# A change to a kernel

A Trainium2 kernel in Tile for eight cores. Each change is traced through the code before it is run; then its result is given, and at the end why.

## The inputs

From the reference program:

~~~python
D_MODEL = 1024
BATCH = 1
SEQ = 256
DEPTH = 1
HEAD_DIM = 128
H_DELTA = D_MODEL // HEAD_DIM
DK_DELTA = HEAD_DIM
DV_DELTA = HEAD_DIM
CONV_WIDTH = 4
CHUNK = 64
H_DIFF = D_MODEL // HEAD_DIM
DH_DIFF = HEAD_DIM // 2
DV_DIFF = HEAD_DIM
Q_BLOCK = 128
N_BUCKETS = 32
MAX_DISTANCE = 128
N_EXPERTS = 32
TOP_K = 4
D_FF = D_MODEL
SWIGLU_LIMIT = 7.0
SWIGLU_ALPHA = 1.702
EXPERT_BLOCK = 256
EPS = 1e-6
W_DELTA_QK = H_DELTA * DK_DELTA
W_DELTA_V = H_DELTA * DV_DELTA
W_DIFF_QK = H_DIFF * 2 * DH_DIFF
W_DIFF_V = H_DIFF * DV_DIFF
CONV_CH = 2 * W_DELTA_QK + W_DELTA_V
IN_SPLITS = (W_DELTA_QK, W_DELTA_QK, W_DELTA_V, W_DELTA_V, H_DELTA, H_DELTA,
             W_DIFF_QK, W_DIFF_QK, W_DIFF_V, D_MODEL, D_MODEL)
D_IN = sum(IN_SPLITS)
kernel_name = 'hybrid_gdn_diffattn_moe_block'
_drawn_inputs = setup_float32
def setup_float32(seed: int = 0) -> dict:
    key = jax.random.key(0)
    ks = jax.random.split(key, 24)
    def nrm(k, shape, scale):
        return scale * jax.random.normal(k, shape, jnp.float32)
    dt = jnp.exp(jax.random.uniform(ks[5], (DEPTH, H_DELTA), jnp.float32, math.log(1e-3), math.log(1e-1)))
    return {
        'x': nrm(ks[0], (BATCH, SEQ, D_MODEL), 1.0),
        'g_mix': 1.0 + nrm(ks[1], (DEPTH, D_MODEL), 0.02),
        'w_in': nrm(ks[2], (DEPTH, D_MODEL, D_IN), D_MODEL ** -0.5),
        'b_gate': nrm(ks[3], (DEPTH, 2, D_MODEL), 0.1),
        'conv_w': nrm(ks[4], (DEPTH, CONV_WIDTH, CONV_CH), CONV_WIDTH ** -0.5),
        'a_log': jnp.log(jax.random.uniform(ks[6], (DEPTH, H_DELTA), jnp.float32, 1.0, 16.0)),
        'dt_bias': dt + jnp.log(-jnp.expm1(-dt)),
        'g_delta_out': 1.0 + nrm(ks[7], (DEPTH, DV_DELTA), 0.02),
        'q_norm': 1.0 + nrm(ks[8], (DEPTH, DH_DIFF), 0.02),
        'k_norm': 1.0 + nrm(ks[9], (DEPTH, DH_DIFF), 0.02),
        'lambda_q1': nrm(ks[10], (DEPTH, DH_DIFF), 0.1),
        'lambda_k1': nrm(ks[11], (DEPTH, DH_DIFF), 0.1),
        'lambda_q2': nrm(ks[12], (DEPTH, DH_DIFF), 0.1),
        'lambda_k2': nrm(ks[13], (DEPTH, DH_DIFF), 0.1),
        'g_subln': 1.0 + nrm(ks[14], (DEPTH, DV_DIFF), 0.02),
        'rel_bias': nrm(ks[15], (N_BUCKETS, H_DIFF), 0.5),
        'w_o': nrm(ks[16], (DEPTH, D_MODEL, D_MODEL), D_MODEL ** -0.5),
        'g_ffn': 1.0 + nrm(ks[17], (DEPTH, D_MODEL), 0.02),
        'w_router': nrm(ks[18], (DEPTH, D_MODEL, N_EXPERTS), D_MODEL ** -0.5),
        'b_router': nrm(ks[19], (DEPTH, N_EXPERTS), 0.01),
        'w_up': nrm(ks[20], (DEPTH, N_EXPERTS, D_MODEL, 2 * D_FF), D_MODEL ** -0.5),
        'b_up': nrm(ks[21], (DEPTH, N_EXPERTS, 2 * D_FF), 0.02),
        'w_down': nrm(ks[22], (DEPTH, N_EXPERTS, D_FF, D_MODEL), D_FF ** -0.5),
        'b_down': nrm(ks[23], (DEPTH, N_EXPERTS, D_MODEL), 0.02),
    }
def setup_float32(seed=0):
    import zlib
    import numpy as np
    out = dict(_drawn_inputs(seed))
    spreads = {}
    factors = {'lambda_q1': 5.385, 'b_up': 5.65, 'b_down': 6.483, 'g_delta_out': 3.145}
    for name, (base, spread) in spreads.items():
        noise = np.random.default_rng([zlib.crc32(name.encode()), seed]).standard_normal(out[name].shape)
        drawn = base * np.exp(spread * noise) if base else spread * noise
        out[name] = __import__('jax').numpy.asarray(drawn.astype(out[name].dtype))
    for name, factor in factors.items():
        out[name] = (out[name] * factor).astype(out[name].dtype)
    return out
def setup_inputs():
    return {k: jnp.asarray(v).astype(jnp.bfloat16) for k, v in setup_float32(0).items()}
~~~

## The kernel

This version passes the check below. Parts that the changes do not touch are left out, as marked.

~~~python
from contextlib import ExitStack
import numpy as np
import ml_dtypes
import concourse.bass as bass
from concourse import mybir
BF = mybir.dt.bfloat16
HF = mybir.dt.float16
F32 = mybir.dt.float32
A = mybir.AluOpType
ACT = mybir.ActivationFunctionType
AX = mybir.AxisListType
ET = mybir.EngineType
EPS = 1e-6
ALL = [list(range(8))]
CAP = 64
def input_shard_spec():
    a = ("core_a", "core_b", "hbm")
    return {
# ... lines 19 to 25 left out
        "rel_bias": (None, a),
    }
def _pack(cols):
    off, o = {}, 0
    for k, v in cols.items():
# ... lines 31 to 33 left out
def _consts():
# ... lines 35 to 37 left out
    keep["ones"] = np.ones((128, 128))
# ... lines 39 to 42 left out
    keep["iota"] = np.broadcast_to(np.arange(1, CAP + 1)[None, :], (128, CAP))
# ... lines 44 to 46 left out
    for n, s in enumerate([1, 2, 4, 8, 16, 32, 64]):
# ... lines 48 to 52 left out
    oh = np.zeros((32, 384), np.float32)
    for m in range(256):
        oh[bucket[255 - m], m] = 1
    s4 = np.zeros((4, 2, 4, CAP), np.float32)
    for k in range(4):
        s4[k, 0, k, :] = 1
        s4[k, 1, k, :] = 2
    bf = ml_dtypes.bfloat16
    return _pack(keep), _pack(mixc), oh.astype(bf), s4.reshape(4, 8 * CAP).astype(bf), np.eye(128).astype(np.float16)
def kernel(tc, ins, outs):
    nc = tc.nc
    V, S, T, G, SP = nc.vector, nc.scalar, nc.tensor, nc.gpsimd, nc.sync
    out = outs[0]
    (ck, koff), (cm, moff), coh, cs4, cid = _consts()
    h_k = nc.inline_tensor(ck, name="cst_k")
    h_m = nc.inline_tensor(cm, name="cst_m")
    h_oh = nc.inline_tensor(coh, name="cst_oh")
    h_s4 = nc.inline_tensor(cs4, name="cst_s4")
    h_id = nc.inline_tensor(cid, name="cst_id")
    pid = nc.partition_id()
    def dep(a, b):
        tc.add_manual_dep(
            a.ins, b.ins.name,
            mybir.DependencyInfo(mybir.DependencyClass.Sync, mybir.DependencyReason.DATA), reason="order")
    with ExitStack() as st:
        cp = st.enter_context(tc.sbuf_pool(name="cp", bufs=1))
        wp = st.enter_context(tc.sbuf_pool(name="wp", bufs=28))
        cur = [cp]
        ps = st.enter_context(tc.psum_pool(name="ps", bufs=1))
        def sb(shape, dt, name, tag=None, bufs=None):
            return cur[0].tile(shape, dt, name=name, tag=tag or name, bufs=bufs)
        def big(shape, dt, name):
            return wp.tile(shape, dt, name=name, tag="w")
        def bank(shape, dt, name, tag="b", bufs=8):
            return ps.tile(shape, dt, name=name, tag=tag, bufs=bufs)
        CK = sb([128, ck.shape[1]], HF, "CK")
        ident = sb([128, 128], HF, "ident")
        identb = sb([128, 128], BF, "identb")
        xo = sb([32, 1024], BF, "xo")
        bup = sb([4, 2048], BF, "bup")
        bdn = sb([4, 1024], BF, "bdn")
        s4 = sb([4, 8, CAP], BF, "s4")
        rowT = sb([128, 40], F32, "rowT")
# ... lines 96 to 99 left out
        hrow = hrowf[:].bitcast(BF)
        wrg = sb([128, 8, 32], F32, "wrg")
        br = sb([32, 32], BF, "br")
        mst = ExitStack()
        cur[0] = mst.enter_context(tc.sbuf_pool(name="mx", bufs=1))
        def ckc(n):
            a, b = koff[n]
            return CK[:, a:b]
        CM = sb([128, cm.shape[1]], HF, "CM")
        def cc(n):
            a, b = moff[n]
# ... lines 111 to 117 stand in the diff
        w3 = ins["w_in"][0].rearrange("(k p) c -> p k c", p=128)
        wba = sb([128, 8, 16], BF, "wba")
        cw = ins["conv_w"][0]
        chain = []
        def load_wi(i):
            d = SP.dma_start(out=wi[i], in_=w3[:, :, bass.ds(pid * 128 + offs[i], 128)])
# ... lines 124 to 173 stand in the diff
            src = ins["w_up"][0, e].rearrange("(h k p) c -> h p k c", p=128, k=4)
            for pr in range(2):
                for kh in range(2):
                    for b in range(2):
                        c = pr * 2 + b
                        w = wp.tile([128, 4, 512], BF, name=f"wu{e}_{c}_{kh}", tag="w")
                        d = SP.dma_start(out=w[:], in_=src[kh][:, :, c * 512:(c + 1) * 512])
                        dep(d, chain[-3])
                        chain.append(d)
                        wu[e][c][kh] = w
            for c in range(4):
                w = wp.tile([128, 2, 1024], BF, name=f"wd{e}_{c}", tag="w")
                d = SP.dma_start(out=w[:], in_=ins["w_down"][0, e, c * 256:(c + 1) * 256, :].rearrange("(k p) c -> p k c", p=128))
                dep(d, chain[-3])
                chain.append(d)
                wd[e][c] = w
        bulk(0)
# ... lines 191 to 197 stand in the diff
        qkg = sb([128, 2], F32, "qkg")
        hT = sb([128, 8, 256], HF, "hT", tag="x4", bufs=2)
# ... lines 200 to 202 left out
        rsb = sb([128, 256], F32, "rsb")
        jk = sb([128, 1024], BF, "jk", tag="f2", bufs=3)
        G1 = sb([128, 256], F32, "G1")
        G2 = sb([128, 256], F32, "G2")
        def sig(e):
            S.activation(e, e, ACT.Exp, scale=-1.0)
            S.activation(e, e, ACT.Ln, bias=1.0)
            S.activation(e, e, ACT.Exp, scale=-1.0)
        def rsq(dst, src, scale):
            S.activation(dst, src, ACT.Ln, bias=epsT[:, 0:1], scale=scale)
            S.activation(dst, dst, ACT.Exp, scale=-0.5)
        def proj(dst, i, ks=range(8)):
            for k in ks:
                T.matmul(dst, lhsT=wi[i][:, k, :], rhs=hT[:, k, :], start=(k == 0), stop=(k == 7))
        sh = {}
        idf = sb([128, 128], F32, "idf")
        def conv(g):
            pc = bank([128, 256], F32, f"pc{g}")
            for j in range(4):
                T.matmul(pc[:], lhsT=dg[:, g * 4 + j, :], rhs=xpad[:, g, j:j + 256], start=(j == 0), stop=(j == 3))
            return pc
# ... lines 224 to 256 stand in the diff
            T.matmul(pkq[:, 0:2, :], lhsT=kn[:, 0:128], rhs=qn[:], start=True, stop=True)
            T.matmul(pkq[:, 2, :], lhsT=kn[:, 128:256], rhs=qn[:, 128:256], start=True, stop=True)
            yield
# ... lines 260 to 266 stand in the diff
            V.tensor_tensor(xpad[:, 2, 3:259], pj[:], rsb[:], A.mult)
            pc = conv(2)
            yield
# ... lines 270 to 281 stand in the diff
            for t in range(2):
                T.transpose(out=pv[:, t, :], in_=sv[:, t * 128:(t + 1) * 128], identity=ident[:])
            T.transpose(out=pv[:, 2, :], in_=sh["AT"][:, 1, :], identity=ident[:])
            yield
# ... lines 286 to 297 stand in the diff
            T.transpose(out=pr[:, 0:8], in_=rows[:], identity=identb[0:8, 0:8])
            V.tensor_copy(rowT[:, 0:8], pr[:, 0:8])
            pT = [bank([128, 4, 256], BF, f"pT{kk}") for kk in range(2)]
            for t in range(2):
                for k in range(8):
                    T.transpose(out=pT[k // 4][:, k % 4, t * 128:(t + 1) * 128], in_=x_sb[:, t, k * 128:(k + 1) * 128], identity=identb[:])
            for t in range(2):
                S.activation(jk[:], x_sb[:, t, :], ACT.Square, accum_out=ss[:, t:t + 1])
            for k in range(8):
                gk = rowT[:, k:k + 1]
                if k not in (3, 6):
                    V.tensor_scalar(hT[:, k, :], pT[k // 4][:, k % 4, :], gk, None, A.mult)
                else:
                    S.activation(hT[:, k, :], pT[k // 4][:, k % 4, :], ACT.Copy, scale=gk)
# ... lines 312 to 314 left out
            pj = bank([128, 256], F32, "pjk")
            proj(pj[:], 0)
# ... lines 317 to 343 stand in the diff
            sh["kn"] = kn_t
            kn = kn_t
# ... lines 346 to 351 stand in the diff
            ATm = sb([128, 7, 2, 128], HF, "ATm")
            for n in range(2):
                V.tensor_tensor(ATm[:, n], AT[:, 0:3:2, :], cc(f"m{n}").unsqueeze(1).to_broadcast([128, 2, 128]), A.mult)
            for n in range(3, 7):
                G.tensor_tensor(ATm[:, n], AT[:, 0:3:2, :], cc(f"m{n}").unsqueeze(1).to_broadcast([128, 2, 128]), A.mult)
            TTc, Tc = [None, None], [None, None]
            def ev(c, dst, src):
                if c == 0:
                    V.tensor_copy(dst, src)
                else:
                    S.copy(dst, src)
            for c in range(2):
                pP = bank([128, 128], F32, f"pP0{c}")
                T.matmul(pP[:], lhsT=ident[:], rhs=ident[:], start=True, stop=False)
                T.matmul(pP[:], lhsT=ATm[:, 0, c, :], rhs=ident[:], start=False, stop=True)
                TTc[c] = sb([128, 128], HF, f"TT0{c}", tag=f"TT{c}", bufs=2)
                V.tensor_tensor(TTc[c][:], ident[:], ATm[:, 0, c, :], A.add)
                Tc[c] = sb([128, 128], HF, f"T0{c}", tag=f"T{c}", bufs=2)
                ev(c, Tc[c][:], pP[:])
            V.tensor_tensor(ATm[:, 2], AT[:, 0:3:2, :], cc("m2").unsqueeze(1).to_broadcast([128, 2, 128]), A.mult)
            sh["AT"] = AT
            for n in range(1, 7):
                IP = [None, None]
                for c in range(2):
                    pP = bank([128, 128], F32, f"pP{n}{c}")
                    T.matmul(pP[:], lhsT=ident[:], rhs=ident[:], start=True, stop=False)
                    T.matmul(pP[:], lhsT=ATm[:, n, c, :], rhs=Tc[c][:], start=False, stop=True)
                    IP[c] = sb([128, 128], HF, f"IP{n}{c}", tag=f"IP{c}", bufs=2)
                    ev(c, IP[c][:], pP[:])
                yield
                for c in range(2):
                    p2 = bank([128, 2, 128], F32, f"pT{n}{c}")
                    if n < 6:
                        T.matmul(p2[:, 0, :], lhsT=TTc[c][:], rhs=IP[c][:], start=True, stop=True)
                        Tc[c] = sb([128, 128], HF, f"T{n}{c}", tag=f"T{c}", bufs=2)
                    T.matmul(p2[:, 1, :], lhsT=IP[c][:], rhs=TTc[c][:], start=True, stop=True)
                    TTc[c] = sb([128, 128], HF, f"TT{n}{c}", tag=f"TT{c}", bufs=2)
# ... lines 389 to 392 left out
            v2, nA, QKT = sh["v2"], sh["nA"], sh["QKT"]
            ww = sb([128, 2, 128], HF, "ww")
            BT = sb([128, 128], HF, "BT")
# ... lines 396 to 398 left out
            S.copy(BT[:], pw1[:, 1, :])
# ... lines 400 to 409 left out
            so = sb([128, 256], BF, "so")
            S.activation(so[:], po[:], ACT.Square)
            og1 = sb([128, 256], F32, "og1")
# ... lines 413 to 419 stand in the diff
            V.tensor_tensor(og1[:], og1[:], rno[:], A.mult)
            mixT = sb([128, 256], HF, "mixT")
            V.tensor_tensor(mixT[:], og1[:], sh["od"][:], A.add)
            part = sb([128, 2, 1024], HF, "part", tag="x4", bufs=2)
            for t in range(2):
                for h in range(2):
                    px = bank([128, 512], F32, f"px{t}{h}")
                    T.matmul(px[:], lhsT=mixT[:, t * 128:(t + 1) * 128], rhs=wo[:, h * 512:(h + 1) * 512], start=True, stop=True)
                    if h == 0:
                        V.tensor_copy(part[:, t, h * 512:(h + 1) * 512], px[:])
                    else:
                        S.copy(part[:, t, h * 512:(h + 1) * 512], px[:])
            sh["part"] = part
        def decay():
            V.tensor_copy(trif[:, 0:128], cc("tri"))
            pba = bank([128, 2, 16], F32, "pba")
# ... lines 436 to 441 stand in the diff
            beta = sb([128, 2], F32, "beta")
            av = sb([128, 2], F32, "av")
# ... lines 444 to 447 left out
            V.tensor_copy(adf[:], adt[:])
            V.tensor_scalar(av[:], ba[:, :, 1], adf[:, 1:2], None, A.add)
            V.tensor_scalar(beta[:], ba[:, :, 0], -40.0, None, A.max)
            S.activation(ab[:], av[:], ACT.Abs)
            S.activation(ab[:], ab[:], ACT.Exp, scale=-1.0)
            S.activation(ea[:], adf[:, 0:1], ACT.Exp)
            S.activation(ab[:], ab[:], ACT.Ln, bias=1.0)
            V.scalar_tensor_tensor(gg[:], av[:], 0.0, ab[:], A.max, A.add)
            V.tensor_scalar(gg[:], gg[:], ea[:, 0:1], -1.0, A.mult, A.mult)
# ... lines 457 to 470 stand in the diff
            sh["E"] = E
            V.tensor_scalar(E[:, 0:2, :].rearrange("p a b -> p (a b)"), pg[:, 0:256], gcc[:, 0:1], 0.0, A.subtract, A.min)
            V.tensor_scalar(E[:, 2, :], pg[:, 128:256], gcc[:, 1:2], 0.0, A.subtract, A.min)
            S.activation(E[:], E[:], ACT.Exp)
            yield
            V.scalar_tensor_tensor(E[:, 0, :], E[:, 0, :], beta[:, 0:1], cc("tri"), A.mult, A.mult)
# ... lines 477 to 483 stand in the diff
            V.tensor_copy(fb[:], pf[:])
            V.memset(fb[:, 256:384], -60000.0)
            fd = nc.dram_tensor("fd_scratch", [1, 384], HF)
            fw = G.dma_start(out=fd[:, :], in_=fb[:])
# ... lines 488 to 507 stand in the diff
            T.matmul(pnd[:], lhsT=cc("bd"), rhs=sqd[:], start=True, stop=True)
            yield
# ... lines 510 to 515 stand in the diff
            pvd = bank([128, 2, 128], F32, "pvd")
            for t in range(2):
# ... lines 518 to 521 left out
            vd = sb([128, 2, 128], HF, "vd")
            for t in range(2):
                S.activation(vd[:, t, :], pvd[:, t, :], ACT.Copy, scale=rs[:, t:t + 1])
            mx = sb([128, 2, 2], F32, "mx")
            zs = sb([128, 2, 2], F32, "zs")
            P1 = sb([128, 2, 384], F32, "P1", tag="s3")
            for m in range(2):
                pS = bank([128, 384], F32, f"pS{m}")
                T.matmul(pS[:, 0:128], lhsT=cc("J"), rhs=Hk[:, 128:256], start=True, stop=False)
                T.matmul(pS[:, 128:384], lhsT=cc("J"), rhs=Hk[:], start=False, stop=False)
                ms = slice(m * 64, m * 64 + 64)
                T.matmul(pS[:, 0:128], lhsT=qkd[ms, 0, 0:128], rhs=qkd[ms, 1, 0:128], start=False, stop=False)
                T.matmul(pS[:, 128:384], lhsT=qkd[ms, 0, 128:256], rhs=qkd[ms, 1, :], start=False, stop=True)
                for t, sl in enumerate([slice(0, 128), slice(128, 384)]):
                    V.tensor_reduce(mx[:, m, t:t + 1], pS[:, sl], AX.X, A.max, negate=True)
                yield
                for t, sl in enumerate([slice(0, 128), slice(128, 384)]):
                    S.activation(P1[:, m, sl], pS[:, sl], ACT.Exp, bias=mx[:, m, t:t + 1], accum_out=zs[:, m, t:t + 1])
# ... lines 540 to 543 left out
            V.tensor_tensor(lp[:], lmb[:, 0:2, :], lmb[:, 2:4, :], A.mult)
            V.tensor_reduce(ld[:], lp[:], AX.X, A.add)
            S.activation(ld[:], ld[:], ACT.Exp)
            V.tensor_scalar(nlam[:], ld[:, 0:1], ld[:, 1:2], 0.2, A.subtract, A.add)
# ... lines 548 to 550 left out
            at = sb([128, 384], HF, "at")
            for t, sl in enumerate([slice(0, 128), slice(128, 384)]):
                V.tensor_scalar(P1[:, 1, sl], P1[:, 1, sl], zs[:, 1, t:t + 1], None, A.mult)
                V.scalar_tensor_tensor(at[:, sl], P1[:, 0, sl], zs[:, 0, t:t + 1], P1[:, 1, sl], A.mult, A.add)
                yield
            pat = bank([128, 3, 128], HF, "pat")
            for i in range(3):
                T.transpose(out=pat[:, i, :], in_=at[:, i * 128:(i + 1) * 128], identity=ident[:])
            atT = sb([128, 3, 128], HF, "atT")
            S.copy(atT[:], pat[:])
# ... lines 561 to 563 left out
            T.matmul(pod[:, 128:256], lhsT=vd[:, 1, :], rhs=atT[:, 2, :], start=False, stop=True)
            sod = sb([128, 256], BF, "sod")
# ... lines 566 to 588 stand in the diff
                yield
            sig(sg[:])
# ... lines 591 to 617 stand in the diff
        recv = sb([128, 2, 1024], HF, "recv", tag="x4", bufs=2)
        with tc.collective(replica_groups=ALL, shared_outs=[recv[:]], sems=1) as c:
# ... lines 620 to 623 left out
        for k in range(8):
            T.matmul(pxt[:, k], lhsT=xo[:, k * 128:(k + 1) * 128], rhs=ident[0:32, 0:32], start=(k == 0), stop=False)
        for k in range(8):
            for t in range(2):
# ... lines 628 to 651 stand in the diff
        V.tensor_scalar(nm[:], mx8[:, 0:1], -1.0, None, A.mult)
        V.memset(mx8[:, 4:8], 3e38)
        lr = sb([32, 32], F32, "lr")
# ... lines 655 to 667 stand in the diff
            inc = c.remote_dma_broadcast_einops(hgf[:], hrowf[:], remote_sem=c.sems[0],
                                                repeat="R (t p) f -> S (R p) t f", sizes={"p": 16})
            c.wait_inc(c.sems[0], inc, acquire=[hgf[:]])
        mst.close()
        cur[0] = st.enter_context(tc.sbuf_pool(name="moe", bufs=1, reuse_waits="tile"))
        wl = sb([128, 2, 4], F32, "wl")
        for t in range(2):
            V.tensor_copy(wl[:, t, :], hgf[:, t, bass.ds(pid * 4 + 512, 4)])
# ... lines 676 to 678 left out
        T.matmul(ppos[:, 0, :], lhsT=ckc("su"), rhs=mk[:, 0, :], start=True, stop=True)
        T.matmul(ppos[:, 1, :], lhsT=ckc("ones"), rhs=mk[:, 0, :], start=True, stop=False)
        T.matmul(ppos[:, 1, :], lhsT=ckc("su"), rhs=mk[:, 1, :], start=False, stop=True)
        posm = sb([128, 2, 4], F32, "posm")
        V.scalar_tensor_tensor(posm[:], ppos[:], 1.0, mk[:], A.add, A.mult)
# ... lines 684 to 691 stand in the diff
            for t in range(2):
                T.matmul(pgx[:], lhsT=hg[:, t, k * 128:(k + 1) * 128], rhs=Pm[:, t], start=(t == 0), stop=(t == 1))
            gk = rowT[:, 20 + k:21 + k]
            if k % 2 == 0:
                V.tensor_scalar(xsT[:, k], pgx[:], gk, None, A.mult)
            else:
                S.activation(xsT[:, k], pgx[:], ACT.Copy, scale=gk)
        part2 = sb([128, 2, 1024], BF, "part2")
        PwT = sb([128, 4, 256], BF, "PwT")
        def combine_weights():
            for t in range(2):
                for e in range(4):
                    V.tensor_scalar(Pw[:, t, e], ckc("iota").unsqueeze(1).to_broadcast([128, 2, CAP]), posm[:, t, e:e + 1],
                                    wl[:, t, e:e + 1], A.is_equal, A.mult)
            pPw = bank([128, 4, 256], BF, "pPw")
            for e in range(4):
                for t in range(2):
                    T.transpose(out=pPw[:, e, t * 128:(t + 1) * 128], in_=Pw[:, t, e, :, :].rearrange("p a b -> p (a b)"), identity=identb[:])
# ... lines 710 to 726 stand in the diff
            ac = sb([128, 256], BF, f"ac{e}{pr}", tag="ac", bufs=2)
            V.tensor_scalar(gm[:], pu[:, 0::2], 7.0, None, A.min)
            S.activation(tg[:], gm[:], ACT.Tanh, scale=0.851)
            V.tensor_scalar(lc[:], pu[:, 1::2], -7.0, 7.0, A.max, A.min)
            V.scalar_tensor_tensor(lc[:], lc[:], 1.0, gm[:], A.add, A.mult)
            V.scalar_tensor_tensor(ac[:], tg[:], 1.0, lc[:], A.add, A.mult)
            acs[e, pr] = ac
        def tr(e, pr):
# ... lines 735 to 755 stand in the diff
                for b in range(2):
                    if e == 0:
                        acc[t][b] = bank([128, 512], F32, f"acc{t}{b}")
# ... lines 759 to 774 stand in the diff
            S.copy(part2[:, t, 512:1024], acc[t][1][:])
# ... lines 776 to 782 left out
        for h in range(2):
            sl = slice(h * 512, (h + 1) * 512)
            pr2 = bank([32, 512], F32, f"pr2{h}")
            for t in range(2):
                T.matmul(pr2[:], lhsT=ckc(f"selr{t}"), rhs=recv2[:, t, sl], start=(t == 0), stop=(t == 1))
            V.tensor_tensor(orow[:, sl], pr2[:], x2r[:, sl], A.add)
# ... lines 789 to 792 left out
        for t in range(2):
            (SP if t == 0 else S).dma_start(out=out[0, t * 128:(t + 1) * 128, :], in_=og[:, t, :])
~~~

## The check

Each version is built for the chip and then run in the instruction-level simulator with its race detector on. The run must end, and the outputs must be finite and agree with the reference within bounds. A version can fail by a data race, a semaphore race, a deadlock, NaN or inf, wrong values, a read of memory that it has not written, or a refusal by the build. The simulator fills memory that was never written with NaN and refuses most reads of bytes that still belong to an earlier tile. Tile gives a tile its slot at its first write; tiles of one tag take their slots in the order in which the code first writes them, while other ready work may be reordered; a deadlock over slots is found when the kernel is built.

## Change 1, to the kernel above

~~~diff
--- before.py
+++ after.py
@@ -111,7 +111,7 @@
             return CM[:, a:b]
         x_sb = sb([128, 2, 1024], BF, "x_sb", tag="x4", bufs=2)
         rows = sb([8, 128], BF, "rows")
-        rowsB = sb([26, 128], BF, "rowsB")
+        rowsB = sb([14, 128], BF, "rowsB")
         wib = [big([128, 2, 8, 128], BF, f"wi{i}") for i in range(5)]
         wi = [wib[i // 2][:, i % 2] for i in range(9)]
         offs = [1024, 0, 2048, 5136, 4112, 6160, 3072, 7184, 8208]
@@ -124,50 +124,55 @@
             if len(chain) >= 3:
                 dep(d, chain[-3])
             chain.append(d)
+        rowsC = sb([12, 128], BF, "rowsC")
+        adt = sb([128, 2], BF, "adt")
+        lmb = sb([128, 4, 64], BF, "lmb")
+        rb = sb([32, 1], BF, "rb")
+        oh = sb([32, 384], BF, "oh")
+        wo = sb([128, 1024], BF, "wo")
+        wr = sb([128, 8, 32], BF, "wr")
         for t in range(2):
             SP.dma_start(out=x_sb[:, t, :], in_=ins["x"][0, t * 128:(t + 1) * 128, :])
         S.dma_start(out=ident[:], in_=h_id[:])
         S.dma_start(out=rows[0:8, :], in_=ins["g_mix"].rearrange("o (k c) -> (o k) c", k=8))
         S.preload_act_table_set("natural_log_exp_and_others")
         load_wi(0)
+        for g in (1, 0, 2):
+            G.dma_start(out=rowsC[4 * g:4 + 4 * g, :], in_=cw[:, bass.ds(pid * 128 + g * 1024, 128)])
         load_wi(1)
-        for g in (1, 0, 2):
-            G.dma_start(out=rowsB[4 * g:4 + 4 * g, :], in_=cw[:, bass.ds(pid * 128 + g * 1024, 128)])
-        G.dma_start(out=rowsB[12:20, :], in_=ins["g_ffn"].rearrange("o (k c) -> (o k) c", k=8))
+        SP.dma_start(out=wba[:], in_=w3[:, :, 4096:4112])
+        G.dma_start(out=adt[:, 0:1], in_=ins["a_log"][:, :].partition_broadcast(128)[:, 0, :])
+        G.dma_start(out=adt[:, 1:2], in_=ins["dt_bias"][:, :].partition_broadcast(128)[:, 0, :])
+        G.dma_start(out=CM[:], in_=h_m[:])
+        G.dma_start(out=rb[:], in_=ins["rel_bias"][:, :])
+        load_wi(3)
+        G.dma_start(out=oh[:], in_=h_oh[:])
         for i, n in enumerate(["q_norm", "k_norm"]):
             for m in range(2):
-                G.dma_start(out=rowsB[20 + i:21 + i, m * 64:(m + 1) * 64], in_=ins[n][:, :])
-        G.dma_start(out=rowsB[22:24, :], in_=ins["b_gate"][0, :, bass.ds(pid * 128, 128)])
-        G.dma_start(out=rowsB[24:25, :], in_=ins["g_delta_out"][:, :])
-        G.dma_start(out=rowsB[25:26, :], in_=ins["g_subln"][:, :])
-        G.dma_start(out=CM[:], in_=h_m[:])
-        G.dma_start(out=CK[:], in_=h_k[:])
+                G.dma_start(out=rowsB[8 + i:9 + i, m * 64:(m + 1) * 64], in_=ins[n][:, :])
+        load_wi(4)
+        SP.dma_start(out=rowsB[10:12, :], in_=ins["b_gate"][0, :, bass.ds(pid * 128, 128)])
+        SP.dma_start(out=rowsB[12:13, :], in_=ins["g_delta_out"][:, :])
         load_wi(2)
-        SP.dma_start(out=wba[:], in_=w3[:, :, 4096:4112])
-        for i in range(3, 9):
-            load_wi(i)
-        adt = sb([128, 2], BF, "adt")
-        G.dma_start(out=adt[:, 0:1], in_=ins["a_log"][:, :].partition_broadcast(128)[:, 0, :])
-        G.dma_start(out=adt[:, 1:2], in_=ins["dt_bias"][:, :].partition_broadcast(128)[:, 0, :])
-        lmb = sb([128, 4, 64], BF, "lmb")
-        rb = sb([32, 1], BF, "rb")
-        G.dma_start(out=rb[:], in_=ins["rel_bias"][:, :])
-        oh = sb([32, 384], BF, "oh")
-        G.dma_start(out=oh[:], in_=h_oh[:])
+        SP.dma_start(out=rowsB[13:14, :], in_=ins["g_subln"][:, :])
+        SP.dma_start(out=rowsB[0:8, :], in_=ins["g_ffn"].rearrange("o (k c) -> (o k) c", k=8))
+        load_wi(5)
         for i, n in enumerate(["lambda_q1", "lambda_q2", "lambda_k1", "lambda_k2"]):
-            G.dma_start(out=lmb[:, i, :], in_=ins[n][:, :].partition_broadcast(128)[:, 0, :])
-        wo = sb([128, 1024], BF, "wo")
+            (G if i % 2 else SP).dma_start(out=lmb[:, i, :], in_=ins[n][:, :].partition_broadcast(128)[:, 0, :])
+        load_wi(6)
+        SP.dma_start(out=wr[:], in_=ins["w_router"][0].rearrange("(k p) e -> p k e", p=128))
+        load_wi(7)
+        for t in range(2):
+            SP.dma_start(out=xo[t * 16:(t + 1) * 16, :], in_=ins["x"][0, bass.ds(pid * 16 + t * 128, 16), :])
+        load_wi(8)
+        SP.dma_start(out=CK[:], in_=h_k[:])
         d = SP.dma_start(out=wo[:], in_=ins["w_o"][0])
         dep(d, chain[-3])
         chain.append(d)
-        for t in range(2):
-            G.dma_start(out=xo[t * 16:(t + 1) * 16, :], in_=ins["x"][0, bass.ds(pid * 16 + t * 128, 16), :])
-        wr = sb([128, 8, 32], BF, "wr")
-        G.dma_start(out=wr[:], in_=ins["w_router"][0].rearrange("(k p) e -> p k e", p=128))
-        G.dma_start(out=br[:], in_=ins["b_router"][:, :].partition_broadcast(32)[:, 0, :])
-        G.dma_start(out=bup[:], in_=ins["b_up"][0])
-        G.dma_start(out=bdn[:], in_=ins["b_down"][0])
-        G.dma_start(out=s4[:].rearrange("k a c -> k (a c)"), in_=h_s4[:])
+        SP.dma_start(out=br[:], in_=ins["b_router"][:, :].partition_broadcast(32)[:, 0, :])
+        SP.dma_start(out=bup[:], in_=ins["b_up"][0])
+        SP.dma_start(out=bdn[:], in_=ins["b_down"][0])
+        SP.dma_start(out=s4[:].rearrange("k a c -> k (a c)"), in_=h_s4[:])
         wu = [[[None] * 2 for _ in range(4)] for _ in range(4)]
         wd = [[None] * 4 for _ in range(4)]
         def bulk(e):
@@ -191,7 +196,7 @@
         bulk(1)
         trif = sb([128, 256], F32, "trif")
         epsT = sb([128, 1], F32, "epsT")
-        one1 = sb([1, 128], HF, "one1")
+        ones = sb([128, 128], HF, "ones")
         xpad = sb([128, 3, 260], HF, "xpad")
         ident2 = sb([128, 2, 128], HF, "ident2")
         dg = sb([128, 12, 128], HF, "dg")
@@ -224,33 +229,30 @@
         def silu_a(g, pc):
             th = sb([128, 256], F32, f"th{g}")
             V.tensor_scalar(th[:], pc[:], -40.0, None, A.max)
-            S.activation(th[:], th[:], ACT.Exp, scale=-1.0)
+            sig(th[:])
             sh[f"th{g}"] = th
         def l2(src, dst, n):
             sq = sb([128, 256], BF, f"sq{n}")
             S.activation(sq[:], src[:], ACT.Square)
             pn = bank([128, 256], F32, f"pn{n}")
-            T.matmul(pn[:], lhsT=ckc("ones"), rhs=sq[:], start=True, stop=True)
+            T.matmul(pn[:], lhsT=ones[:], rhs=sq[:], start=True, stop=True)
             yield
             rn = sb([128, 256], F32, f"rn{n}")
             rsq(rn[:], pn[:], 1.0)
             yield
             V.tensor_tensor(dst[:], src[:], rn[:], A.mult)
-        def qv():
+        def qch():
             V.tensor_tensor(xpad[:, 0, 3:259], sh["pjq"][:], rsb[:], A.mult)
             pc = conv(0)
             yield
             silu_a(0, pc)
             yield
             th = sh["th0"]
-            S.activation(th[:], th[:], ACT.Ln, bias=1.0)
-            S.activation(th[:], th[:], ACT.Exp, scale=-1.0)
-            yield
             sq_ = sb([128, 256], F32, "sq_")
             V.tensor_tensor(sq_[:], th[:], pc[:], A.mult)
-            yield
             qn = sb([128, 256], HF, "qn")
             yield from l2(sq_, qn, "q")
+            sh["qn"] = qn
             yield
             pkq = bank([128, 3, 128], F32, "pkq")
             kn = sh["kn"]
@@ -260,7 +262,7 @@
             QKT = sb([128, 3, 128], HF, "QKT")
             V.scalar_tensor_tensor(QKT[:], pkq[:], 128 ** -0.5, sh["E"][:], A.mult, A.mult)
             sh["QKT"] = QKT
-            yield
+        def vch():
             pj = bank([128, 256], F32, "pjv")
             proj(pj[:], 2)
             yield
@@ -270,12 +272,11 @@
             silu_a(2, pc)
             yield
             th = sh["th2"]
-            S.activation(th[:], th[:], ACT.Ln, bias=1.0)
-            S.activation(th[:], th[:], ACT.Exp, scale=-1.0)
-            yield
             sv = sb([128, 256], HF, "sv")
             V.tensor_tensor(sv[:], th[:], pc[:], A.mult)
-            yield
+            sh["sv"] = sv
+        def vtr():
+            sv = sh["sv"]
             v2 = sb([128, 2, 128], HF, "v2")
             nA = sb([128, 128], HF, "nA")
             pv = bank([128, 3, 128], HF, "pv")
@@ -286,12 +287,11 @@
             V.tensor_copy(v2[:], pv[:, 0:2, :])
             S.activation(nA[:], pv[:, 2, :], ACT.Copy, scale=-1.0)
             sh["v2"], sh["nA"] = v2, nA
-            yield
         def main():
             V.memset(epsT[:], EPS)
             V.memset(trif[:, 128:256], 1.0)
             V.memset(xpad[:, :, 0:3], 0.0)
-            V.memset(one1[:], 1.0)
+            V.memset(ones[:], 1.0)
             V.tensor_copy(identb[:], ident[:])
             V.tensor_copy(idf[:], ident[:])
             pr = bank([128, 34], BF, "pr")
@@ -317,27 +317,26 @@
             prs = bank([128, 256], F32, "prs")
             T.matmul(prs[:], lhsT=trif[:, 128:256], rhs=rsd[:].rearrange("p a b -> p (a b)"), start=True, stop=True)
             S.copy(rsb[:], prs[:])
+            prC = bank([128, 12], BF, "prC")
+            T.transpose(out=prC[:], in_=rowsC[:], identity=identb[0:12, 0:12])
+            V.tensor_copy(rowT[:, 8:20], prC[:])
+            for j in (4, 5, 6, 7):
+                V.tensor_scalar(dg[:, j, :], ident[:], rowT[:, 8 + j:9 + j], None, A.mult)
+            V.tensor_tensor(xpad[:, 1, 3:259], pj[:], rsb[:], A.mult)
             pjq = bank([128, 256], F32, "pjq")
             proj(pjq[:], 1)
             sh["pjq"] = pjq
-            V.tensor_tensor(xpad[:, 1, 3:259], pj[:], rsb[:], A.mult)
-            prB = bank([128, 26], BF, "prB")
-            T.transpose(out=prB[:], in_=rowsB[:], identity=identb[0:26, 0:26])
-            V.tensor_copy(rowT[:, 8:34], prB[:])
-            for j in (4, 5, 6, 7):
+            pc = conv(1)
+            yield
+            for j in (0, 1, 2, 3):
                 V.tensor_scalar(dg[:, j, :], ident[:], rowT[:, 8 + j:9 + j], None, A.mult)
-            for j in (0, 1, 2, 3, 8, 9, 10, 11):
+            for j in (8, 9, 10, 11):
                 G.tensor_scalar(dg[:, j, :], ident[:], rowT[:, 8 + j:9 + j], None, A.mult)
+            silu_a(1, pc)
+            yield
+            S_ = sh["th1"]
             sk = sb([128, 256], F32, "sk")
-            pc = conv(1)
-            silu_a(1, pc)
-            yield
-            S_ = sh["th1"]
-            S.activation(S_[:], S_[:], ACT.Ln, bias=1.0)
-            S.activation(S_[:], S_[:], ACT.Exp, scale=-1.0)
-            yield
             V.tensor_tensor(sk[:], S_[:], pc[:], A.mult)
-            yield
             kn_t = sb([128, 256], HF, "kn_t")
             for _ in l2(sk, kn_t, "k"):
                 yield
@@ -346,6 +345,7 @@
             pkk = bank([128, 3, 128], F32, "pkk")
             T.matmul(pkk[:, 0:2, :], lhsT=kn[:, 0:128], rhs=kn[:], start=True, stop=True)
             T.matmul(pkk[:, 2, :], lhsT=kn[:, 128:256], rhs=kn[:, 128:256], start=True, stop=True)
+            yield
             E = sh["E"]
             AT = sb([128, 3, 128], HF, "AT")
             V.tensor_tensor(AT[:], pkk[:], E[:], A.mult)
@@ -413,7 +413,7 @@
             V.tensor_tensor(og1[:], po[:], G1[:], A.mult)
             yield
             pno = bank([128, 256], F32, "pno")
-            T.matmul(pno[:], lhsT=ckc("ones"), rhs=so[:], start=True, stop=True)
+            T.matmul(pno[:], lhsT=ones[:], rhs=so[:], start=True, stop=True)
             rno = sb([128, 256], F32, "rno")
             rsq(rno[:], pno[:], 1.0 / 128)
             yield
@@ -436,6 +436,7 @@
             for t in range(2):
                 for k in range(8):
                     T.matmul(pba[:, t, :], lhsT=hT[:, k, t * 128:(t + 1) * 128], rhs=wba[:, k, :], start=(k == 0), stop=(k == 7))
+            yield
             ba = sb([128, 2, 2], F32, "ba")
             for t in range(2):
                 V.tensor_scalar(ba[:, t, :].unsqueeze(2), pba[:, t].rearrange("p (b h) -> p b h", b=2)[:, :, bass.ds(pid, 1)], rs[:, t:t + 1], None, A.mult)
@@ -457,14 +458,15 @@
             gb2 = sb([128, 2, 128], F32, "gb2")
             for t in range(2):
                 V.tensor_copy(gb2[:, t, :], gg[:, t:t + 1].to_broadcast([128, 128]))
-            yield
             sig(beta[:])
+            yield
             pg = bank([128, 258], F32, "pg")
             T.matmul(pg[:, 0:256], lhsT=gb2[:, 0, :], rhs=trif[:], start=True, stop=False)
             T.matmul(pg[:, 128:256], lhsT=gb2[:, 1, :], rhs=trif[:, 0:128], start=False, stop=False)
             T.matmul(pg[:, 256:257], lhsT=trif[:, 0:128], rhs=gg[:, 0:1], start=False, stop=False)
             T.matmul(pg[:, 257:258], lhsT=trif[:, 128:256], rhs=gg[:, 0:1], start=False, stop=False)
             T.matmul(pg[:, 257:258], lhsT=trif[:, 0:128], rhs=gg[:, 1:2], start=False, stop=True)
+            yield
             gcc = sb([128, 2], F32, "gcc")
             V.tensor_copy(gcc[:], pg[:, 256:258])
             E = sb([128, 3, 128], F32, "E")
@@ -477,7 +479,16 @@
             V.tensor_scalar(E[:, 1, :], E[:, 1, :], beta[:, 0:1], None, A.mult)
             V.scalar_tensor_tensor(E[:, 2, :], E[:, 2, :], beta[:, 1:2], cc("tri"), A.mult, A.mult)
             yield
-        def side():
+        gs8 = sb([128, 1], F32, "gs8")
+        def rowprep():
+            prB = bank([128, 14], BF, "prB")
+            T.transpose(out=prB[:], in_=rowsB[:], identity=identb[0:14, 0:14])
+            V.tensor_copy(rowT[:, 20:34], prB[:])
+            V.tensor_scalar(qkg[:, 0:1], rowT[:, 28:29], 0.125, None, A.mult)
+            V.tensor_copy(qkg[:, 1:2], rowT[:, 29:30])
+            V.tensor_scalar(gs8[:], rowT[:, 33:34], 0.8, None, A.mult)
+            yield
+        def bias():
             pf = bank([1, 384], F32, "pf")
             T.matmul(pf[:], lhsT=rb[:], rhs=oh[:], start=True, stop=True)
             fb = sb([1, 384], HF, "fb")
@@ -488,20 +499,16 @@
             Hk = sb([128, 256], HF, "Hk")
             fr = G.dma_start(out=Hk[:], in_=bass.AP(fd, 0, [[1, 128], [1, 256]]))
             dep(fr, fw)
-            V.tensor_scalar(qkg[:, 0:1], rowT[:, 28:29], 0.125, None, A.mult)
-            V.tensor_copy(qkg[:, 1:2], rowT[:, 29:30])
-            gs8 = sb([128, 1], F32, "gs8")
-            V.tensor_scalar(gs8[:], rowT[:, 33:34], 0.8, None, A.mult)
-            yield
+            sh["Hk"] = Hk
+            yield
+        def diff():
             qkd = sb([128, 2, 256], HF, "qkd")
             qks = sb([128, 2, 256], F32, "qks", tag="f2", bufs=3)
-            for i, slot in enumerate([4, 3]):
+            for i, slot in ((1, 3), (0, 4)):
                 pd = bank([128, 256], F32, f"pd{i}")
-                proj(pd[:], slot, range(0, 4))
+                proj(pd[:], slot)
                 yield
-                proj(pd[:], slot, range(4, 8))
                 V.tensor_tensor(qks[:, i, :], pd[:], rsb[:], A.mult)
-                yield
             sqd = sb([128, 2, 256], BF, "sqd")
             S.activation(sqd[:], qks[:], ACT.Square)
             pnd = bank([128, 2, 256], F32, "pnd")
@@ -510,6 +517,7 @@
             rnd = sb([128, 2, 256], F32, "rnd", tag="f2", bufs=3)
             rsq(rnd[:], pnd[:], 1.0 / 64)
             yield
+            Hk = sh["Hk"]
             for i in range(2):
                 V.scalar_tensor_tensor(qkd[:, i, :], qks[:, i, :], qkg[:, i:i + 1], rnd[:, i, :], A.mult, A.mult)
             yield
@@ -566,23 +574,24 @@
             S.activation(sod[:], pod[:], ACT.Square)
             yield
             pnod = bank([128, 256], F32, "pnod")
-            T.matmul(pnod[:], lhsT=ckc("ones"), rhs=sod[:], start=True, stop=True)
+            T.matmul(pnod[:], lhsT=ones[:], rhs=sod[:], start=True, stop=True)
             od = sb([128, 256], F32, "od")
             rod = sb([128, 256], F32, "rod")
             rsq(rod[:], pnod[:], 1.0 / 128)
             V.tensor_tensor(od[:], pod[:], rod[:], A.mult)
+            V.tensor_tensor(od[:], od[:], G2[:], A.mult)
             sh["od"] = od
             yield
+        def gates():
             za = sb([128, 256], F32, "za")
             sg = sb([128, 3, 256], F32, "sg", tag="s3")
             for q in range(3):
                 pz = bank([128, 256], F32, f"pz{q}")
-                proj(pz[:], 6 + q, range(0, 4))
+                proj(pz[:], 6 + q)
                 yield
-                proj(pz[:], 6 + q, range(4, 8))
                 if q == 0:
                     V.tensor_tensor(za[:], pz[:], rsb[:], A.mult)
-                    V.tensor_scalar(sg[:, 0, :], za[:], -40.0, None, A.max)
+                    G.tensor_scalar(sg[:, 0, :], za[:], -40.0, None, A.max)
                 else:
                     V.tensor_tensor(sg[:, q, :], pz[:], rsb[:], A.mult)
                     V.tensor_scalar(sg[:, q, :], sg[:, q, :], rowT[:, 29 + q:30 + q], -40.0, A.add, A.max)
@@ -591,27 +600,28 @@
             yield
             V.scalar_tensor_tensor(za[:], za[:], rowT[:, 32:33], sg[:, 0, :], A.mult, A.mult)
             V.tensor_tensor(G1[:], za[:], sg[:, 1, :], A.mult)
-            V.scalar_tensor_tensor(od[:], od[:], gs8[:, 0:1], sg[:, 2, :], A.mult, A.mult)
+            V.tensor_scalar(G2[:], sg[:, 2, :], gs8[:, 0:1], None, A.mult)
             yield
         with tc.manual_schedule(engines={ET.PE, ET.DVE, ET.Activation}):
-            m, dcy, sd, qq = main(), decay(), side(), qv()
-            next(m)
-            for _ in range(3):
-                next(dcy)
-                next(m)
-            next(qq)
-            for _ in dcy:
-                pass
-            next(m)
-            next(qq)
-            next(sd)
-            import itertools
-            fill = itertools.chain(qq, sd)
+            m = main()
+            ch = {"d": decay(), "q": qch(), "v": vch(), "t": vtr(), "r": rowprep(), "b": bias(), "f": diff(), "g": gates()}
+            def run(seq):
+                for c in seq:
+                    if c == "m":
+                        next(m, None)
+                    else:
+                        next(ch[c], "end")
+            run("m" "d" "q" "m" "d" "q" "m" "d" "b" "f" "m" "d" "q" "d" "f" "m" "q" "d" "r" "f")
+            run("m" "v" "q")
+            rest = ["q", "qfv", "fv", "fv", "ft", "ftg", "fg", "fg", "fg", "fg", "fg", "fg", "fg", "f", "f", "f", "f"]
+            for c in rest:
+                run("m")
+                run(c)
+            for k, g in ch.items():
+                for _ in g:
+                    print("LEFT", k)
             for _ in m:
-                for _ in range(3):
-                    next(fill, None)
-            for _ in fill:
-                raise AssertionError("side work left")
+                print("LEFT m")
         part = sh["part"]
         bulk(2)
         G.tensor_tensor(wrg[:], wr[:], rowT[:, 20:28].unsqueeze(2).to_broadcast([128, 8, 32]), A.mult)
@@ -628,24 +638,25 @@
                 T.matmul(pxt[:, k, t, :], lhsT=recv[:, t, k * 128:(k + 1) * 128], rhs=ckc("sel16"), start=False, stop=(k == 7 and t == 1))
         x2T = sb([128, 8, 32], F32, "x2T")
         V.tensor_copy(x2T[:], pxt[:].rearrange("p k t q -> p k (t q)"))
-        ssr = sb([32, 2], F32, "ssr")
-        jr = sb([32, 1024], BF, "jr", tag="f2", bufs=3)
+        sqx = sb([128, 8, 32], BF, "sqx")
+        S.activation(sqx[:], x2T[:], ACT.Square)
+        plg = bank([32, 64], F32, "plg")
+        for k in range(8):
+            T.matmul(plg[:, 0:32], lhsT=x2T[:, k, :], rhs=wrg[:, k, :], start=(k == 0), stop=(k == 7))
+        pss = bank([32, 2], F32, "pss")
+        for k in range(8):
+            T.matmul(pss[:, 0:1], lhsT=sqx[:, k, :], rhs=ones[:, 0:1], start=(k == 0), stop=(k == 7))
+        rr = sb([32, 1], F32, "rr")
+        S.activation(rr[:], pss[:, 0:1], ACT.Ln, bias=epsT[0:32, 0:1], scale=1.0 / 1024)
+        S.activation(rr[:], rr[:], ACT.Exp, scale=-0.5)
         pxr = [bank([32, 512], F32, f"pxr{h}") for h in range(2)]
         for h in range(2):
             sl = slice(h * 512, (h + 1) * 512)
             T.matmul(pxr[h][:], lhsT=ident[0:32, 0:32], rhs=xo[:, sl], start=True, stop=False)
             for t in range(2):
                 T.matmul(pxr[h][:], lhsT=ckc(f"selr{t}"), rhs=recv[:, t, sl], start=False, stop=(t == 1))
-            S.activation(jr[:, sl], pxr[h][:], ACT.Square, accum_out=ssr[:, h:h + 1])
-        rr = sb([32, 1], F32, "rr")
-        V.tensor_scalar(rr[:], ssr[:, 0:1], ssr[:, 1:2], 1.0 / 1024, A.add, A.mult)
-        S.activation(rr[:], rr[:], ACT.Ln, bias=epsT[0:32, 0:1])
-        S.activation(rr[:], rr[:], ACT.Exp, scale=-0.5)
-        plg = bank([32, 32], F32, "plg")
-        for k in range(8):
-            T.matmul(plg[:], lhsT=x2T[:, k, :], rhs=wrg[:, k, :], start=(k == 0), stop=(k == 7))
         lg = sb([32, 32], F32, "lg")
-        V.scalar_tensor_tensor(lg[:], plg[:], rr[:, 0:1], br[:], A.mult, A.add)
+        V.scalar_tensor_tensor(lg[:], plg[:, 0:32], rr[:, 0:1], br[:], A.mult, A.add)
         mx8 = sb([32, 8], F32, "mx8")
         V.max(mx8[:], lg[:])
         nm = sb([32, 1], F32, "nm")
@@ -655,13 +666,13 @@
         V.match_replace(lr[:], mx8[:], lg[:], -3e38)
         ex = sb([32, 32], F32, "ex")
         S.activation(ex[:], lg[:], ACT.Exp, bias=nm[:, 0:1])
-        S.activation(hrow[:, 512:1024], pxr[1][:], ACT.Copy, scale=rr[:, 0:1])
+        for h in range(2):
+            S.activation(hrow[:, h * 512:(h + 1) * 512], pxr[h][:], ACT.Copy, scale=rr[:, 0:1])
         V.tensor_tensor(lr[:], lr[:], lg[:], A.not_equal)
         esum = sb([32, 1], F32, "esum")
         V.scalar_tensor_tensor(ex[:], ex[:], 1.0, lr[:], A.mult, A.mult, accum_out=esum[:])
         V.reciprocal(esum[:], esum[:])
         V.tensor_scalar(hrowf[:, 512:544], ex[:], esum[:, 0:1], None, A.mult)
-        V.tensor_scalar(hrow[:, 0:512], pxr[0][:], rr[:, 0:1], None, A.mult)
         for h in range(2):
             V.tensor_copy(x2r[:, h * 512:(h + 1) * 512], pxr[h][:])
         with tc.collective(replica_groups=ALL, shared_outs=[hgf[:]], sems=1) as c:
@@ -684,8 +695,8 @@
         Pm = sb([128, 2, 4, CAP], BF, "Pm")
         Pw = sb([128, 2, 4, 2, CAP], BF, "Pw")
         for t in range(2):
-            for e in range(4):
-                V.tensor_scalar(Pm[:, t, e, :], ckc("iota"), posm[:, t, e:e + 1], None, A.is_equal)
+            V.tensor_tensor(Pm[:, t], ckc("iota").unsqueeze(1).to_broadcast([128, 4, CAP]),
+                            posm[:, t, :].unsqueeze(2).to_broadcast([128, 4, CAP]), A.is_equal)
         xsT = sb([128, 8, 4, CAP], BF, "xsT")
         for k in range(8):
             pgx = bank([128, 4 * CAP], F32, f"pgx{k}")
@@ -710,17 +721,22 @@
             S.copy(PwT[:], pPw[:])
         acc = [[None] * 2 for _ in range(2)]
         actT, acs, yes = {}, {}, {}
-        def up(e, pr):
-            if pr == 0:
-                actT[e] = sb([128, 4, 128], BF, f"actT{e}", tag="actT", bufs=2)
-            pu = bank([128, 512], F32, f"pu{e}{pr}")
-            for b in range(2):
-                cb = pr * 2 + b
-                T.matmul(pu[b * 64:b * 64 + 64, :], lhsT=s4[:, e, :], rhs=bup[:, cb * 512:(cb + 1) * 512], start=True, stop=False)
-            for k in range(8):
+        pus, pys = {}, {}
+        def up_mm(e, pr, ks):
+            if ks[0] == 0:
+                if pr == 0:
+                    actT[e] = sb([128, 4, 128], BF, f"actT{e}", tag="actT", bufs=2)
+                pus[e, pr] = bank([128, 512], F32, f"pu{e}{pr}")
+                for b in range(2):
+                    cb = pr * 2 + b
+                    T.matmul(pus[e, pr][b * 64:b * 64 + 64, :], lhsT=s4[:, e, :], rhs=bup[:, cb * 512:(cb + 1) * 512], start=True, stop=False)
+            pu = pus[e, pr]
+            for k in ks:
                 for b in range(2):
                     T.matmul(pu[b * 64:b * 64 + 64, :], lhsT=xsT[:, k, e, :], rhs=wu[e][pr * 2 + b][k // 4][:, k % 4, :],
                              start=False, stop=(k == 7))
+        def up_el(e, pr):
+            pu = pus[e, pr]
             gm = sb([128, 256], F32, f"gm{e}{pr}", tag="gm", bufs=2)
             lc = sb([128, 256], F32, f"lc{e}{pr}", tag="lc", bufs=2)
             tg = sb([128, 256], F32, f"tg{e}{pr}", tag="tg", bufs=2)
@@ -735,21 +751,22 @@
             pat = bank([128, 2, 128], BF, f"paT{e}{pr}")
             for j in range(2):
                 T.transpose(out=pat[:, j, :], in_=acs[e, pr][:, j * 128:(j + 1) * 128], identity=identb[:])
-            V.tensor_copy(actT[e][:, pr * 2:pr * 2 + 2, :], pat[:])
-        def down(e):
-            py = bank([128, 512], F32, f"py{e}")
-            for b in range(2):
-                T.matmul(py[b * 64:b * 64 + 64, :], lhsT=s4[:, 4 + e, :], rhs=bdn[:, b * 512:(b + 1) * 512], start=True, stop=False)
-            for kt in range(8):
+            S.copy(actT[e][:, pr * 2:pr * 2 + 2, :], pat[:])
+        def down(e, kts):
+            if kts[0] == 0:
+                pys[e] = bank([128, 512], F32, f"py{e}")
+                for b in range(2):
+                    T.matmul(pys[e][b * 64:b * 64 + 64, :], lhsT=s4[:, 4 + e, :], rhs=bdn[:, b * 512:(b + 1) * 512], start=True, stop=False)
+            py = pys[e]
+            for kt in kts:
                 pr, hh, j = kt // 4, (kt // 2) % 2, kt % 2
-                if kt == 4:
-                    tr(e, 1)
                 for b in range(2):
                     T.matmul(py[b * 64:b * 64 + 64, :], lhsT=actT[e][:, pr * 2 + j, hh * 64:hh * 64 + 64],
                              rhs=wd[e][kt // 2][:, kt % 2, b * 512:(b + 1) * 512], start=False, stop=(kt == 7))
-            ye = sb([128, 512], BF, f"ye{e}", tag="ye", bufs=2)
-            S.activation(ye[:], py[:], ACT.Copy, scale=0.5)
-            yes[e] = ye
+            if kts[-1] == 7:
+                ye = sb([128, 512], BF, f"ye{e}", tag="ye", bufs=2)
+                S.activation(ye[:], py[:], ACT.Copy, scale=0.5)
+                yes[e] = ye
         acc = [[None] * 2 for _ in range(2)]
         def comb(e):
             for t in range(2):
@@ -759,16 +776,27 @@
                     T.matmul(acc[t][b][:], lhsT=PwT[b * 64:b * 64 + 64, e, t * 128:(t + 1) * 128], rhs=yes[e][b * 64:b * 64 + 64, :],
                              start=(e == 0), stop=(e == 3))
         with tc.manual_schedule(engines={ET.PE, ET.DVE, ET.Activation}):
+            lo, hi = range(0, 4), range(4, 8)
             for e in range(4):
-                up(e, 0)
+                up_mm(e, 0, lo)
                 if e == 0:
                     combine_weights()
                     bulk(3)
                 else:
+                    tr(e - 1, 1)
+                up_mm(e, 0, hi)
+                up_el(e, 0)
+                if e:
+                    down(e - 1, hi)
+                up_mm(e, 1, lo)
+                tr(e, 0)
+                if e:
                     comb(e - 1)
-                up(e, 1)
-                tr(e, 0)
-                down(e)
+                up_mm(e, 1, hi)
+                up_el(e, 1)
+                down(e, lo)
+            tr(3, 1)
+            down(3, hi)
             comb(3)
         for t in range(2):
             V.tensor_copy(part2[:, t, 0:512], acc[t][0][:])
~~~

### Trace

1. Hunks in order.
- `rowsB` shrinks from 26 to 14 rows, with a new `rowsC` of 12 rows for the conv weights. The small loads are reordered between the SP and GpSimd queues.
- `one1` becomes `ones`, [128,128] HF.
- `silu_a` now calls the full `sig`.
- `qv` is split into `qch`, `vch` and `vtr`.
- `main` gets the bank `prC`, and its `dg` writes are moved around a new yield.
- `decay` gets more yields.
- `side` is split into `rowprep`, `bias`, `diff` and `gates`. `G2` joins the `od` product.
- A string-driven schedule `run(...)` replaces the old loops.
- The router's sum of squares moves to matmuls (`sqx`, `pss`), and the `hrow` writes go to ScalarE.
- `Pm` is built with one broadcast `tensor_tensor` per t.
- The expert loop is split into `up_mm`, `up_el` and `down(e, kts)`.

2. Row indices. Does every consumer of `rowT` still find its column? `prC` fills `rowT[:, 8:20]`, the 12 conv rows in the order 4g+j. `prB`, now 14 rows, fills 20:34. `rowsB[0:8]` (g_ffn) gives 20..27, and rows 8 and 9 (q_norm, k_norm) give 28 and 29. Rows 10:12 (b_gate) give 30 and 31, row 12 gives 32, row 13 gives 33. `gates` reads `rowT[:, 29 + q:30 + q]` for q=1,2, so 30 and 31, then 32. `gs8` reads 33. All rows of both tiles are loaded, and the identity slices 0:12 and 0:14 match the row counts.

3. `ones` is written by `V.memset(ones[:], 1.0)` in the first segment of `main`. Its readers `l2`, `pnod`, `pno` and `pss` come later. It is a 2-byte SBUF operand beside BF operands, and `ones[:, 0:1]` as rhs gives one output column in `pss[:, 0:1]`.

4. The schedule by hand. It begins `"m" "d" "q" "m" "d" "q" "m" "d" "b" "f" ...`.
- m1 runs `main` up to its first printed yield. It loads `rowT[:, 8:20]`, then executes `for j in (4, 5, 6, 7): V.tensor_scalar(dg[:, j, :], ...)`, then writes `xpad[:, 1, 3:259]`. It projects into `pjq`, sets `sh["pjq"]`, runs `pc = conv(1)` and yields.
- conv(1) reads `dg[:, 4..7]`, all written just before.
- d1 copies `trif`, computes `pba` and yields.
- q1 is the first segment of `qch`: `V.tensor_tensor(xpad[:, 0, 3:259], sh["pjq"][:], rsb[:], A.mult)`, then `pc = conv(0)`, then yield.

5. Who wrote the `dg` rows that conv(0) reads? Its line is `T.matmul(pc[:], lhsT=dg[:, g * 4 + j, :], ...)`, so with g=0 it takes `dg[:, 0]` to `dg[:, 3]`. The only writer of those rows is `for j in (0, 1, 2, 3): V.tensor_scalar(dg[:, j, :], ...)`. That loop now stands after the yield that follows `pc = conv(1)`, so it belongs to m2, the fourth item of the string. At q1 only rows 4..7 are written. An unseen yield among the left-out lines of `main` could only end m1 earlier, which writes no more.

6. Could something reorder the two? PE and DVE are both inside `tc.manual_schedule`, so they follow the code's order. Dependencies are also traced in that order. The q1 matmuls come first as readers, and the later `dg[:, 0..3]` writes become write-after-read on them. There is no edge from those writes to conv(0).
The old schedule ran `next(qq)` only after several `next(m)`, and the first of those segments already contained the whole `dg` fill, so the change removes that ordering.
`dg` is a bufs=1 tile already placed by its rows 4..7, so the build has a slot and need not object. The bytes of rows 0..3, 1024 bytes per partition, have no earlier writer shown. The read is of unwritten memory.

7. Would a slot deadlock be found earlier, at build? Live banks of tag "b":
- After m1: `pjq` and `pc1`; m1 allocates exactly eight tiles, with `pr`, `pT0`, `pT1`, `pjk`, `prs` and `prC` all evacuated inside it.
- d1 adds `pba`. q1 frees `pjq` and adds `pc0`. d2 frees `pba`.
- m3 frees `pc1` and adds `pnk`. d3 adds `pg`. b1 uses `pf` briefly. f1 adds `pd1`. That makes about four live.
- m4 frees `pnk` and d4 frees `pg`. q3 swaps `pc0` for `pnq`, f2 swaps `pd1` for `pd0`, and m5 adds `pkk`.
- In m6 and after, at most two `pP` or `p2` banks stand beside `pnd`, `pjv` and `pkq`.

The printed part stays under eight. The number of yields in the left-out parts of `main` and `diff` cannot be read.

8. Other shared names.
- `sh["E"]` is set in d4, before m6 and q7.
- `sh["kn"]` is set in m5, before q6.
- `sh["Hk"]` is set in `bias`, before f5, if the left-out lines add no yield.
- `sh["AT"]` is set in m6, before `t`. `vch` uses four steps (v, qfv, fv, fv) and sets `sh["sv"]` before the first `t`.
- conv(2) reads rows 8..11, written on GpSimd in m2, and its step comes in the first `rest` item carrying v. That order is right.
- `gates` needs eight steps and the string gives eight `g`. Whether `diff` reads `G2` after the last of them depends on left-out yields.

9. Router and experts.
- `G.tensor_scalar(sg[:, 0, :], za[:], ...)` touches SBUF only, which is legal because the Trainium skill's "PSUM — Partial Sum Buffer" bars GpSimd from PSUM alone.
- `plg` and `pss` are separate banks, each a single group.
- In the expert loop, `tr(e, 0)` precedes `down(e, lo)`, and `tr(e - 1, 1)` precedes `down(e - 1, hi)`. `actT` with bufs=2 covers e and e-1.
- `comb(e - 1)` follows `down(e - 1, hi)`, where `yes` is set. `combine_weights` runs at e=0, before any `comb`.

Nothing in these places fails.

10. Weighing. The q1 read of `dg[:, 0:4]` before m2 writes it is certain on every schedule, because the later writes are write-after-read on it and no edge leads back from the write. It occurs near the kernel's start. NaN ranks second. A build deadlock is not supported by the bank count. The forecast is a read of never-written memory.

Verdict before the run: it reads memory that it has not written, or goes out of bounds (chance of passing: 4 in 100).

### Result

The version deadlocked.

~~~text
concourse.bass_interp.DeadlockException: Deadlock detected!
Tile sg_654 (needed by I-686, InstTensorScalarPtr from kernel.py::594) is waiting for a slot of tag 's3' of pool 'mx' (bufs=1); all of that tag's slots are held by P1_625.
Tile wu2_2_0_840 (needed by I-841, InstDMACopy from kernel.py::185) is waiting for a slot of tag 'w' of pool 'wp' (bufs=28); all of that tag's slots are held by wd0_0_203, wd0_1_205, wd0_2_207, wd0_3_209, wd1_0_227, wd1_1_229, wd1_2_231, wd1_3_233, wu0_0_0_187, wu0_0_1_191, wu0_1_0_189, wu0_1_1_193, wu0_2_0_195, wu0_2_1_199, wu0_3_0_197, wu0_3_1_201, wu1_0_0_211, wu1_0_1_215, wu1_1_0_213, wu1_1_1_217, wu1_2_0_219, wu1_2_1_223, wu1_3_0_221, wu1_3_1_225, wu2_0_0_832, wu2_0_1_836, wu2_1_0_834, wu2_1_1_838.
If the tiles on a line above must be live at the same time, raise bufs= for their tag or give some of them another tag.
Core 0, ins I-732, InstTensorScalarPtr from kernel.py::597 deadlocked waiting for instruction I-731, InstTensorTensor from kernel.py::596 to complete in instruction I-732
Core 0, ins I-737, InstTensorCopy from kernel.py::360 deadlocked waiting for instruction I-732, InstTensorScalarPtr from kernel.py::597 to start in instruction I-737
Core 0, ins I-744, InstTensorScalarPtr from kernel.py::561 deadlocked waiting for instruction I-737, InstTensorCopy from kernel.py::360 to start in instruction I-744
Core 0, ins I-745, InstTensorScalarPtr from kernel.py::562 deadlocked waiting for instruction I-744, InstTensorScalarPtr from kernel.py::561 to complete in instruction I-745
Core 0, ins I-756, InstMatmult from kernel.py::387 deadlocked waiting for instruction I-737, InstTensorCopy from kernel.py::360 to complete in instruction I-756
Core 0, ins I-758, InstTensorCopy from kernel.py::360 deadlocked waiting for instruction I-756, InstMatmult from kernel.py::387 to complete in instruction I-758
[cut]
~~~

## Trying a fix

`sg_654`, first written by I-686 (line 594), waits for the one `s3` slot, which `P1_625` holds. The line-597 write I-732 waits for I-731 (line 596); queued behind on VectorE are the copy I-737 and then I-744/I-745 (lines 561/562), `P1`'s last uses. The list `rest` runs `g` before `diff` ends: a cycle. `wu2_2_0_840` waits downstream; the message is cut. `sg` needs another slot. `x4` has one that `x_sb` likely leaves early, without new space.

Separately, as step 5 found, `conv(0)` reads `dg` rows 0..3 before m2 writes them; the yield must follow that loop. The numbers put `at` in item 9 of `rest` (from 0). `G2`'s read, likely `G1`'s too, may fall in item 12 before the last `g`, which must move to item 11.

~~~diff
--- before.py
+++ after.py
@@ -328,7 +328,7 @@
             sh["pjq"] = pjq
             pc = conv(1)
-            yield
             for j in (0, 1, 2, 3):
                 V.tensor_scalar(dg[:, j, :], ident[:], rowT[:, 8 + j:9 + j], None, A.mult)
+            yield
             for j in (8, 9, 10, 11):
                 G.tensor_scalar(dg[:, j, :], ident[:], rowT[:, 8 + j:9 + j], None, A.mult)
@@ -585,5 +585,5 @@
         def gates():
             za = sb([128, 256], F32, "za")
-            sg = sb([128, 3, 256], F32, "sg", tag="s3")
+            sg = sb([128, 3, 256], F32, "sg", tag="x4", bufs=2)
             for q in range(3):
                 pz = bank([128, 256], F32, f"pz{q}")
@@ -614,5 +614,5 @@
             run("m" "d" "q" "m" "d" "q" "m" "d" "b" "f" "m" "d" "q" "d" "f" "m" "q" "d" "r" "f")
             run("m" "v" "q")
-            rest = ["q", "qfv", "fv", "fv", "ft", "ftg", "fg", "fg", "fg", "fg", "fg", "fg", "fg", "f", "f", "f", "f"]
+            rest = ["q", "qfv", "fv", "fv", "ft", "ftg", "fg", "fg", "fg", "fg", "fg", "fgg", "f", "f", "f", "f", "f"]
             for c in rest:
                 run("m")
~~~

`sg` needs 3072 of the 4096 bytes in an `x4` slot. `x_sb` is last read in m1 as printed, `hT` at `pz2`, and `sg` by the last `g`, so both slots are free for `part` and `recv`. The `dg` rows now precede `conv(0)`, and `G1` and `G2` are written by item 11. Remaining risks are a left-out use of `x4`, a left-out yield that moves a reader, and faults past the build that the deadlock hid. Passing is likelier than not. Chance of passing: 77 in 100.

The patched version passed the check.

The run confirms that the patched version builds and passes; it was not run on a chip. Moving `sg` to `x4` cures the deadlock. It ties `sg` to the slots of `x_sb`, `hT`, `part` and `recv`. No run tested the `dg` and `rest` hunks alone, and the latter guesses at left-out yields. "`P1`'s last uses" is false: the `at` loop reads `P1` again for t=1.

## Why change 1 failed

The deciding rule comes from the message and Tile's release of tiles: with bufs=1 a second tile of the tag gets no slot until every access to the first has finished. On an engine in manual order, those accesses must not stand behind work that needs the second tile. Before the change, `side` finished with `P1` before it wrote `sg`, so the shared tag was safe.

The build stops while the instructions are being ordered, so no program exists.

The trace in hindsight. Step 7 went wrong. It asked about a slot deadlock, but counted only the banks of tag "b", and step 10 turned that into "A build deadlock is not supported by the bank count". The SBUF tag `s3` was never visited, although the diff's context printed it on `sg` and the kernel printed it on `P1`. The bank count for m6 and after also leaves out banks that `vtr`, `diff` and `gates` open there, such as `pv`, `pS0` and `pz0`, though no line shown of the message waits for a bank.

The list `rest` runs `f` beside `g` in eight items, and four more `f` follow the last `g`. Step 8 counted the eight `g` steps correctly, but used them only to ask about `G2`.

Steps 5 and 6 found a separate ordering fault in the printed lines: conv(0) is issued before the loop that writes `dg[:, 0]` to `dg[:, 3]`. The build stopped before that read could run. The patched version lacks it, because the yield now follows that loop. Step 10 ranked it first, yet a build deadlock comes before any read.

To carry over. When a sequential generator is split and its parts are interleaved in a manual schedule, list every tag shared across the new parts, SBUF as well as PSUM. Where a later tile has to take an earlier tile's slot, check that no access to the earlier tile stands, on an in-order engine, behind work that needs the later one.
